# A change to a kernel

A Trainium2 kernel in raw Bass. Each change is traced through the code before it is run; then its result is given, and at the end why.

## The inputs

From the reference program:

~~~python
D_MODEL = 1024
BATCH = 1
SEQ = 512
DEPTH = 2
GRID_W = 64
CTX_LEN = 256
D_MIX = D_MODEL
HEAD_DIM = 64
POOL_GROUPS = 4
POOL_WINDOWS = (2, 4, 8, 16)
POOL_DIM = D_MIX // 4
POOL_GROUP_DIM = POOL_DIM // POOL_GROUPS
NA_HEADS = (D_MIX - POOL_DIM) // 2 // HEAD_DIM
NA_DIM = NA_HEADS * HEAD_DIM
NA_KH = 8
NA_KW = 16
RET_HEADS = (D_MIX - POOL_DIM - NA_DIM) // HEAD_DIM
RET_DIM = RET_HEADS * HEAD_DIM
RET_CHUNK = 128
D_FF = 2816
CONV_W = 3
ROPE_BASE = 10000.0
ROT_QUARTER = HEAD_DIM // 4
EPS = 1e-6
NEG_INF = -1e30
IN_SIZES = (POOL_DIM, NA_DIM, NA_DIM, NA_DIM, RET_DIM, RET_DIM, RET_DIM, RET_DIM)
IN_DIM = sum(IN_SIZES)
SPLIT_POINTS = tuple(int(s) for s in np.cumsum(IN_SIZES)[:-1])
DEPTH_2 = 1
MEM_TOKENS = 256
MLA_HEADS = 8
MLA_NOPE = 64
MLA_ROPE = 32
MLA_V = 64
MLA_Q_RANK = 256
MLA_KV_RANK = 128
Q_BLOCK = 128
HY_WIDTH = D_MODEL - MLA_HEADS * MLA_V
HY_ORDER = 2
HY_DIRS = 2
HY_BANDS = 16
HY_EMB = 1 + 2 * HY_BANDS
HY_FFN = 64
HY_TARGET = 1e-2
OFF_Q = 0
def setup_inputs(seed=0):
    out = dict(first_inputs(seed))
    for name, value in second_inputs(seed + 1).items():
        if name != "x":
            out[name + "_2"] = value
    return out
def setup_inputs(seed=0):
    import zlib
    import numpy as np
    out = dict(_drawn_inputs(seed))
    spreads = {}
    factors = {'norm1_g': 3.088,
     'na_rpb': 8.0,
     'ret_gn_g': 7.065,
     'norm2_g': 2.959,
     'conv_b': 2.903,
     'q_norm_g_2': 3.444,
     'hy_freq_2': 5.769,
     'attn_out_g_2': 3.779,
     'hy_out_g_2': 3.539,
     'cross_norm_g_2': 8.0,
     'mem_norm_g_2': 8.0,
     'ffn_norm_g_2': 2.827,
     'b_route_group_2': 23.953,
     'b_route_expert_2': 14.23,
     'final_norm_g_2': 7.795}
    for name, (base, spread) in spreads.items():
        noise = np.random.default_rng([zlib.crc32(name.encode()), seed]).standard_normal(out[name].shape)
        drawn = base * np.exp(spread * noise) if base else spread * noise
        out[name] = __import__('jax').numpy.asarray(drawn.astype(out[name].dtype))
    for name, factor in factors.items():
        out[name] = (out[name] * factor).astype(out[name].dtype)
    return out
~~~

## The kernel

This version passes the check below. Parts that the changes do not touch are left out, as marked.

~~~python
import contextlib
import math
import numpy as np
import concourse.bass as bass
from concourse import mybir
from concourse.alu_op_type import AluOpType as ALU
F32 = mybir.dt.float32
F32R = mybir.dt.float32r
ACT = mybir.ActivationFunctionType
AX = mybir.AxisListType.X
P = 128
D = 1024
KT = D // P
S = 512
CTX = 256
T = S + CTX
DEPTH = 2
# ... lines 18 to 20 left out
HEAD = 64
HEADS = 6
# ... lines 23 to 25 left out
STRIP = 2048
RING = 3
MLA_HEADS = 8
MEM_HEADS = 4
EXPERTS = 32
GROUPS = 4
SLOTS = 64
# ... lines 33 to 36 left out
POOL, NAQ, NAK, RQ, RK, GATE, NPX = 0, 2, 5, 8, 11, 14, 17
# ... lines 38 to 73 left out
WIDTH = [len(rows) // P * len(cols) for _, rows, cols in PLAN]
def pack_strip(matrix, rows, cols):
    a = matrix[rows][:, cols]
    a = a.reshape(len(rows) // P, P, len(cols)).transpose(1, 0, 2).reshape(P, -1)
    return a
class Columns:
    def __init__(self):
        self.at, self.n = {}, 0
    def add(self, name, count):
        self.at[name] = self.n
        self.n += count
    def __getitem__(self, name):
        return self.at[name]
# ... lines 87 to 93 stand in the diff
                      ("last_g", KT), ("hy_f", 4), ("w1", 64), ("w2", 64), ("route_b", 4 * 36)):
    VEC.add(_name, _count)
def tiles_of(v):
    return np.reshape(v, (-1, P)).T
def pack_vectors(x):
    out = np.zeros((P, VEC.n), np.float32)
    def put(name, a):
        out[:a.shape[0], VEC[name]:VEC[name] + a.shape[1]] = a
    for l in range(DEPTH):
        for name in ("b_mod", "norm1_g", "norm2_g", "conv_b", "pool_scale", "ret_gn_g"):
            put((name, l), tiles_of(x[name][l]))
# ... lines 105 to 110 stand in the diff
    for name, key in (("final_g", "final_g"), ("mix_g", "mix_norm_g_2"), ("q_g", "q_norm_g_2"),
                      ("kv_g", "kv_norm_g_2"), ("hy_cw", "hy_conv_w_2"), ("hy_cb", "hy_conv_b_2"),
                      ("attn_g", "attn_out_g_2"), ("hyout_g", "hy_out_g_2"), ("cross_g", "cross_norm_g_2"),
                      ("mem_g", "mem_norm_g_2"), ("ffn_g", "ffn_norm_g_2"), ("last_g", "final_norm_g_2")):
        put(name, tiles_of(x[key]))
    put("hy_f", np.stack([x["hy_b1_2"][0], x["hy_b2_2"][0], x["hy_freq_2"][0, 0], x["hy_freq_2"][0, 1]], axis=1))
    put("w1", x["hy_w1_2"][0])
    put("w2", x["hy_w2_2"][0])
    bias = np.concatenate([x["b_route_group_2"][0], x["b_route_expert_2"][0]])
    put("route_b", np.broadcast_to(np.tile(bias, 4), (P, 144)))
    return out
def constants():
    f = np.float64
    p = np.arange(P)[:, None]
    out = {}
    inv = np.zeros((P, 2, T), f)
    for g, w in enumerate(WINDOWS):
        for a, n in ((0, S), (S, CTX)):
            i = np.arange(n)
            inv[64 * (g % 2):64 * (g % 2) + 64, g // 2, a:a + n] = 1.0 / (np.clip(i - w // 2 + w, 0, n) - np.clip(i - w // 2, 0, n))
    out["pool"] = inv.reshape(P, -1)
    freq = 10000.0 ** (-np.arange(16) / 16.0)
    freq = freq.astype(np.float32)
    pos = np.arange(S)
    ang = np.stack([(pos // GRID_W).astype(np.float32)[None, :] * freq[:, None],
                    (pos % GRID_W).astype(np.float32)[None, :] * freq[:, None]]).astype(np.float32)
    within = np.arange(P) % 64
    axis, i = within // 32, within % 16
    a = ang[axis, i]
    swap = np.zeros((P, P), f)
    for q in range(P):
# ... lines 142 to 150 stand in the diff
    s96 = np.zeros((P, S), f)
    c96[64:96], s96[64:96] = np.cos(ang), np.sin(ang)
    swap = np.zeros((P, P), f)
    for q in range(64, 96):
        first = q < 80
        swap[q + 16 if first else q - 16, q] = -1.0 if first else 1.0
    out["rope96"] = np.concatenate([c96, s96, swap], axis=1)
    n, k = np.arange(S)[:, None], np.arange(S)[None, :]
    cos = np.cos(2 * np.pi * (n * k % NFFT) / NFFT)
    sin = np.sin(2 * np.pi * (n * k % NFFT) / NFFT)
    sin[:, 0] = 1.0 - 2.0 * (np.arange(S) % 2)
    def tiled(m):
        return m.reshape(4, P, S).transpose(1, 0, 2).reshape(P, 4 * S)
    out["dft"] = np.concatenate([tiled(cos), tiled(sin), tiled(sin.T)], axis=1)
# ... lines 165 to 178 left out
    earlier = p < np.arange(P)[None, :]
    slot = np.broadcast_to(SLOTS * np.arange(EXPERTS)[None, :], (P, EXPERTS))
# ... lines 181 to 200 left out
    for i, ((name, l), rows, cols) in enumerate(PLAN):
# ... lines 202 to 204 left out
    both = np.concatenate([x[name][0].reshape(EXPERTS, KT, P, 256) for name in ("w_gate_2", "w_up_2")], axis=3)
# ... lines 206 to 221 left out
        self.sem = nc.alloc_semaphore(name)
        self.base = self.n = 0
    def up(self, by=1):
        self.n += by
        return self.sem
    def at(self, k):
        return self.base + k
# ... lines 229 to 233 left out
def settle(engine, instruction, signal):
    instruction.then_inc(signal.up(), 1)
    engine.wait_ge(signal.sem, signal.now())
class Unit:
    def __init__(self, need, weight, tiles, partitions, width, rows=None):
        self.need, self.weight, self.tiles, self.rows = need, weight, tiles, rows
        self.partitions, self.width = partitions, width
def tiles_in(width, *areas):
    return [a[:, i * width:(i + 1) * width] for a in areas for i in range(a.shape[1] // width)]
def pieces(width):
    return [(a, min(a + 512, width)) for a in range(0, width, 512)]
# ... lines 245 to 258 left out
        for half in range(2):
# ... lines 260 to 278 left out
        b, vstep = self.b, self.b.sig("vector_step")
        dve.wait_ge(self.summed.sem, self.summed.at(self.count))
        ps = self.sums_ps[:, 0:4 * self.count].rearrange("p (m s) -> p m s", s=2)
# ... lines 282 to 292 left out
class Builder:
    def __init__(self, nc, t, out):
# ... lines 295 to 305 left out
        self.xn = alloc("xn", KT * T, twin=True)
# ... lines 307 to 315 left out
        self.ps = nc.alloc_psum_tensor("ps", [P, 4096], F32)[:, :]
        self.ident = self.base[:, 0:P]
# ... lines 318 to 321 left out
        self.earlier = self.base[:, 3 * P + 10:4 * P + 10]
# ... lines 323 to 330 left out
        self.landed = [nc.alloc_semaphore(f"strip_landed_{i}") for i in range(RING)]
        self.done = self.sig("product_done")
    def sig(self, name):
        if name not in self.signals:
            self.signals[name] = Signal(self.nc, name)
        return self.signals[name]
# ... lines 337 to 342 left out
    def v(self, name, i=0, n=1):
        a = VEC[name] + i
        return self.vec[:, a:a + n]
    def bank(self, b, width=512, rows=P, first=0):
        return self.ps[first:first + rows, b * 512:b * 512 + width]
    def load_strips(self, sp):
        until = min(len(self.freed_at) + RING, STRIPS)
        for i in range(self.issued, until):
            if i >= RING:
                sp.wait_ge(self.done.sem, self.freed_at[i - RING])
            slot = i % RING
            sp.dma_start(self.ring[:, slot * STRIP:slot * STRIP + WIDTH[i]],
                         self.t["stream"][i, :, 0:WIDTH[i]]).then_inc(self.landed[slot], 16)
        self.issued = until
    def strip(self, pe, i):
        pe.wait_ge(self.landed[i % RING], 16 * (i // RING + 1))
# ... lines 359 to 383 left out
    def load(self, items):
        landed = self.sig("inputs_landed")
        with self.stage() as block:
            @block.scalar
            def _(act):
                for dst, src in items:
                    act.dma_start(dst, src).then_inc(landed.up(16), 16)
                act.wait_ge(landed.sem, landed.now())
    def norm(self, dst, src, kt, width, segments, tmp, load=(), ahead=None):
# ... lines 393 to 395 left out
        scaled, shifted, vstep = self.sig("scaled"), self.sig("shifted"), self.sig("vector_step")
        landed = self.sig("inputs_landed")
# ... lines 398 to 513 left out
                def take(i):
                    dve.wait_ge(done.sem, ends[i])
                    finish(dve, i, place(i)).then_inc(taken.up(), 1)
# ... lines 517 to 533 left out
    def attention(self, heads, nq, width, depth, q, k, bias, v, outs, scale, tmp, modulation=None):
        nk = width // P
        scored, tk = self.sig("scored"), self.sig("max_taken")
        exped, normed, turned = self.sig("exponentials"), self.sig("normalised"), self.sig("turned")
        copied, valued, stored = self.sig("turned_copied"), self.sig("valued"), self.sig("stored")
        vstep, bias_in = self.sig("vector_step"), self.sig("bias_landed")
        n_out = len(outs(0))
        pbuf = [tmp[:, i * width:(i + 1) * width] for i in range(3)]
        at = 3 * width
# ... lines 543 to 552 left out
        with self.stage() as block:
            @block.tensor
            def _(pe):
                def scores(u):
                    h, i = divmod(u, nq)
                    if u >= score_buffers:
                        before = tk if bias else exped
                        pe.wait_ge(before.sem, before.at(u - score_buffers + 1))
                    for d in range(depth):
                        for a, b, keys in k(h)[d]:
                            mm = pe.matmul(spsum[u % score_buffers][:, a:b], q(h, i)[d], keys, start=d == 0, stop=d == depth - 1)
                    mm.then_inc(scored.up(), 1)
                def values(h):
                    pe.wait_ge(copied.sem, copied.at((h + 1) * nq))
                    for n in range(n_out):
                        m = h * n_out + n
                        if m >= len(opsum):
                            pe.wait_ge(stored.sem, stored.at(m - len(opsum) + 1))
                        dst = outs(h)[n]
                        r0, rows = dst.base_partition(), dst.shape[0]
                        for j in range(nk):
                            mm = pe.matmul(opsum[m % len(opsum)][r0:r0 + rows, 0:nq * P], v(h, j, n), pt[h % 2][:, j, :],
                                           start=j == 0, stop=j == nk - 1)
                        mm.then_inc(valued.up(), 1)
# ... lines 577 to 608 left out
            def _(dve):
                def top(u):
                    h, i = divmod(u, nq)
                    b = u % 4
                    dve.wait_ge(scored.sem, scored.at(u + 1))
                    src, s = spsum[u % score_buffers], scale
                    if bias:
                        if i == 0:
                            dve.wait_ge(bias_in.sem, bias_in.at(16 * (h + 1)))
                        if u >= 3:
                            dve.wait_ge(turned.sem, turned.at(u - 2))
# ... lines 620 to 631 left out
                def store(h):
                    for n in range(n_out):
                        m = h * n_out + n
                        dve.wait_ge(valued.sem, valued.at(m + 1))
                        dst = outs(h)[n]
                        r0, rows = dst.base_partition(), dst.shape[0]
                        dve.tensor_copy(dst, opsum[m % len(opsum)][r0:r0 + rows, 0:nq * P]).then_inc(stored.up(), 1)
# ... lines 639 to 650 left out
            def _(act):
                def exponentials(u):
                    b = u % 4
                    act.wait_ge(tk.sem, tk.at(u + 1))
                    if not bias and u >= 3:
                        act.wait_ge(turned.sem, turned.at(u - 2))
# ... lines 657 to 669 left out
    def _turn_copy(self, act, u, nq, nk, turned, copied, valued, n_out, pt, tpsum):
        h, i = divmod(u, nq)
        if i == 0 and h >= 2:
            act.wait_ge(valued.sem, valued.at((h - 1) * n_out))
        act.wait_ge(turned.sem, turned.at(u + 1))
        act.activation(pt[h % 2][:, :, i * P:(i + 1) * P], tpsum.rearrange("p (k q) -> p k q", k=nk), ACT.Copy).then_inc(copied.up(), 1)
    def start(self):
        landed, done = self.sig("inputs_landed"), self.sig("conditioned")
        zeroed = self.sig("zeroed")
        with self.stage() as block:
# ... lines 680 to 683 left out
            def _(act):
                for dst, src in ((self.vec, self.t["vectors"]), (self.base, self.t["base"])):
                    act.dma_start(dst, src).then_inc(landed.up(16), 16)
                act.dma_start(self.h, self.t["tokens"]).then_inc(self.sig("tokens_landed").up(16), 16)
                act.wait_ge(landed.sem, landed.now())
# ... lines 689 to 713 left out
    def segments(self, l, which, need_ctx=True):
# ... lines 715 to 719 left out
    def input_projection(self, l, need_ctx):
        xn = self.xn.rearrange("p (k t) -> p k t", k=KT)
        px = self.big[:, 0:NPX * T].rearrange("p (n t) -> p n t", n=NPX)
        pv = self.big[:, NPX * T:NPX * T + 6 * 768].rearrange("p (n c) -> p n c", n=6)
        self.px, self.pv = px, pv
# ... lines 725 to 739 left out
    def pooling(self, l, need_ctx):
        px, y = self.px, self.xn.rearrange("p (k t) -> p k t", k=KT)
# ... lines 742 to 745 left out
        width = lead + S + gap + CTX + lead
        buf = [[w[:, 2 * T + (5 * n + j) * width:2 * T + (5 * n + j + 1) * width] for j in range(5)] for n in range(2)]
        runs = [(0, S, lead), (S, T, lead + S + gap)] if need_ctx else [(0, S, lead)]
        landed = self.sig("inputs_landed")
        step, ready = [self.sig("pool_step"), self.sig("vector_step")], [self.sig("pooled_0"), self.sig("pooled_1")]
        done = self.sig("product_done")
        def windows(eng, n):
# ... lines 753 to 757 left out
            for level in range(2 + 2 * n):
                dst = buf[n][(level + 1) % 4]
                if level > 0:
                    src, half = buf[n][level % 4], 2 ** (level - 1)
# ... lines 762 to 769 left out
            for a, b, o in runs:
                eng.tensor_tensor(buf[n][4][:, a:b], buf[n][4][:, a:b], px[:, n, a:b], ALU.subtract).then_inc(ready[n].up(), 1)
        with self.stage() as block:
            @block.sync
            def _(sp):
                sp.dma_start(inv, self.t["pool"].rearrange("p (n t) -> p n t", n=2)).then_inc(landed.up(16), 16)
# ... lines 776 to 778 left out
            def _(pool):
                pool.wait_ge(landed.sem, landed.at(16))
                windows(pool, 0)
            @block.vector
            def _(dve):
                dve.wait_ge(landed.sem, landed.at(16))
# ... lines 785 to 788 left out
                        dve.tensor_scalar(y[:, n, a:b], self.ps[:, n * 1024 + a:n * 1024 + b], self.v(("pool_scale", l), n), None, ALU.mult)
            @block.tensor
            def _(pe):
                for n in range(2):
                    pe.wait_ge(ready[n].sem, ready[n].at(len(runs)))
# ... lines 794 to 799 left out
    def rotate(self):
        px = self.px
# ... lines 802 to 804 left out
    def _rotate(self, tiles, rows, table, tmp):
        r = slice(0, rows)
        cos, sin, swap = table[:, 0:S], table[:, S:2 * S], table[:, 2 * S:2 * S + P]
        done, turned, cosined = self.sig("product_done"), self.sig("sines_taken"), self.sig("cosines_taken")
        with self.stage() as block:
            @block.tensor
            def _(pe):
                for i, t in enumerate(tiles):
                    if i >= 8:
                        pe.wait_ge(turned.sem, turned.at(i - 7))
# ... lines 815 to 827 left out
    def neighbourhood(self, l):
        px, pv, y = self.px, self.pv, self.xn.rearrange("p (k t) -> p k t", k=KT)
        def rows(h):
            return slice(64 * (h % 2), 64 * (h % 2) + 64)
# ... lines 832 to 834 left out
        self.attention(
# ... lines 836 to 840 left out
            outs=lambda h: [y[rows(h), 2 + h // 2, 0:S]],
            scale=HEAD ** -0.5, tmp=self.work, modulation=modulation)
    def context_attention(self):
        px, pv, y = self.px, self.pv, self.xn.rearrange("p (k t) -> p k t", k=KT)
        def rows(h):
            return slice(64 * (h % 2), 64 * (h % 2) + 64)
        self.attention(
            HEADS, 2, CTX, 1,
            q=lambda h, i: [px[rows(h), NAQ + h // 2, S + i * P:S + (i + 1) * P]],
            k=lambda h: [[(0, CTX, px[rows(h), NAK + h // 2, S:T])]],
            bias=None,
            v=lambda h, j, n: pv[:, 4 + j, h * 64:(h + 1) * 64],
            outs=lambda h: [y[rows(h), 2 + h // 2, S:T]],
            scale=HEAD ** -0.5, tmp=self.work)
# ... lines 855 to 962 stand in the diff
        w = self.work
        sq = [w[:, i * T:i * T + width] for i in range(3)]
        rstd = [w[:, (3 + i) * T:(3 + i) * T + width] for i in range(3)]
        ga = [w[:, (6 + i) * T:(6 + i) * T + width] for i in range(3)]
        meant, centred, squared = self.sig("summed"), self.sig("centred"), self.sig("squared")
        varied, rooted, vstep, gated = self.sig("varied"), self.sig("rooted"), self.sig("vector_step"), self.sig("gated")
        with self.stage() as block:
            @block.tensor
            def _(pe):
                for i in range(3):
                    for a, b in pieces(width):
# ... lines 974 to 981 left out
            def _(act):
                for i in range(3):
                    act.activation(ga[i], px[:, GATE + i, 0:width], ACT.Silu).then_inc(gated.up(), 1)
# ... lines 985 to 1000 left out
                    settle(dve, dve.scalar_tensor_tensor(out=t, in0=t, scalar=self.v(("ret_gn_g", l), i), in1=rstd[i],
                                                         op0=ALU.mult, op1=ALU.mult), vstep)
                    dve.wait_ge(gated.sem, gated.at(i + 1))
                    settle(dve, dve.tensor_tensor(t, t, ga[i], ALU.mult), vstep)
    def output_projection(self, src, segments, residual):
        width = segments[-1][1]
        units = [Unit([m // 2], halves(m), range(KT), P, width) for m in range(KT)]
        def finish(eng, i, ps):
            for a, b, gate in segments:
                if gate is None:
                    ins = eng.tensor_tensor(residual(i)[:, a:b], ps[:, a:b], residual(i)[:, a:b], ALU.add)
                else:
                    ins = eng.scalar_tensor_tensor(out=residual(i)[:, a:b], in0=ps[:, a:b], scalar=gate(i), in1=residual(i)[:, a:b],
# ... lines 1014 to 1020 left out
    def ffn_up(self, l, need_ctx):
        xn = self.xn.rearrange("p (k t) -> p k t", k=KT)
        width = T if need_ctx else S
# ... lines 1024 to 1033 left out
        silued, zeroed, vstep, gated = self.sig("silued"), self.sig("zeroed"), self.sig("vector_step"), self.sig("gated")
# ... lines 1035 to 1042 left out
        def half(i, c):
            a = (first + i) % RING * STRIP
            slot = self.ring[:, a:a + STRIP]
            return [tiled(view)[:, :, c * P:(c + 1) * P] for view in (slot, self.rounded(slot))]
        cw = lambda j, t: self.v(("conv_w", l), j * 2 * FT + t)
        with self.stage() as block:
# ... lines 1049 to 1073 left out
            def _(act):
                act.wait_ge(zeroed.sem, zeroed.at(1))
                def high(i, c):
                    self.strip(act, first + i)
                    act.wait_ge(done.sem, done.at(2 * (i - 1) + c + 1))
                    act.activation(high_w[c], half(i, c)[0], ACT.Copy).then_inc(strip_high.up(), 1)
# ... lines 1080 to 1084 left out
                for i in range(FT):
                    for c in range(2):
# ... lines 1087 to 1089 left out
                        for a, b, o in runs:
                            ps = self.ps[:, (i % 2) * 2048 + c * 1024 + a:(i % 2) * 2048 + c * 1024 + b]
                            ins = act.activation(u[:, i % 2, c, o:o + b - a], ps, ACT.Copy)
                        ins.then_inc(copied.up(), 1)
# ... lines 1094 to 1128 left out
    def ffn_down(self, l, need_ctx):
        width = T if need_ctx else S
# ... lines 1131 to 1133 left out
        def finish(eng, i, ps):
            for a, b, gate in segments:
                ins = eng.scalar_tensor_tensor(out=self.h[:, i, a:b], in0=ps[:, a:b], scalar=gate(i), in1=self.h[:, i, a:b],
# ... lines 1137 to 1140 left out
    def layer(self, l):
        need_ctx = l < DEPTH - 1
        xn = self.xn.rearrange("p (k t) -> p k t", k=KT)
# ... lines 1144 to 1153 left out
        width = T if need_ctx else S
# ... lines 1155 to 1159 left out
    def xns(self, n, width, col=0):
# ... lines 1161 to 1167 left out
        settle(eng, eng.scalar_tensor_tensor(out=arg, in0=k, scalar=-two_pi_hi, in1=arg, op0=ALU.mult, op1=ALU.add), vstep)
        settle(eng, eng.scalar_tensor_tensor(out=arg, in0=k, scalar=-two_pi_lo, in1=arg, op0=ALU.mult, op1=ALU.add), vstep)
        top = float(np.nextafter(np.float32(math.pi), np.float32(0)))
        return eng.tensor_scalar(arg, arg, top, -top, ALU.min, ALU.max)
    def hyena_inputs(self):
        xn = self.xn
        return [(xn[:, 0:S + 4], self.t["hyena"]), (xn[0:65, 1024:3072], self.t["filter"]), (xn[:, 3072:5120], self.t["decay"]),
                (self.work[:, 0:6144], self.t["dft"])]
    def hyena_filters(self):
# ... lines 1177 to 1188 left out
        done, vstep, ready, sined = self.sig("product_done"), self.sig("vector_step"), self.sig("reduced"), self.sig("sined")
        with self.stage() as block:
# ... lines 1191 to 1196 left out
            def _(dve):
                dve.memset(h[1][64:65, :], 1.0)
                for i in range(2):
# ... lines 1200 to 1202 left out
                    self.sine(dve, h[i][r, :], k[r, :], vstep).then_inc(ready.up(), 1)
            @block.scalar
            def _(act):
                act.activation(decay, decay, ACT.Abs).then_inc(sined.up(), 1)
                for i in range(2):
                    act.wait_ge(ready.sem, ready.at(i + 1))
# ... lines 1209 to 1211 left out
        with self.stage() as block:
            @block.tensor
            def _(pe):
                for u, (t, c) in enumerate(units):
                    if u >= 8:
                        pe.wait_ge(multiplied.sem, multiplied.at(u - 7))
                    pe.matmul(self.bank(u % 8), h[1][0:65, t * P:(t + 1) * P], filt[0:65, c * S:(c + 1) * S], start=True, stop=True).then_inc(done.up(), 1)
# ... lines 1219 to 1272 left out
        xn = self.xns(KT, S)
# ... lines 1274 to 1288 left out
        done, vstep, conv, turned = self.sig("product_done"), self.sig("vector_step"), self.sig("convolved"), self.sig("turned")
# ... lines 1290 to 1395 left out
        table = self.work[:, 8192:9344]
# ... lines 1397 to 1423 left out
        def rows(h):
            return slice(64 * (h % 2), 64 * (h % 2) + 64)
# ... lines 1426 to 1435 left out
        xn = self.xns(KT, S)
# ... lines 1437 to 1440 left out
        keys, v, q, o = self.bigs(4096, KT, 256), self.bigs(6144, 2, D), self.bigs(8192, KT, S), self.bigs(12288, KT, S)
# ... lines 1442 to 1466 left out
        xn = self.xns(KT, S)
# ... lines 1468 to 1470 left out
        at = [0]
        def take(*dims):
            n = int(np.prod(dims))
            a = tmp[:, at[0]:at[0] + n]
            at[0] += n
            return a.rearrange("p (a b) -> p a b", a=dims[0]) if len(dims) > 1 else a
# ... lines 1477 to 1491 left out
        done, vstep, exped, ready = self.sig("product_done"), self.sig("vector_step"), self.sig("exponentials"), self.sig("argued")
        turned, copied, stored = self.sig("turned"), self.sig("copied"), self.sig("outputs_stored")
# ... lines 1494 to 1664 left out
        rows = self.big[:, 0:8192].rearrange("p (e t c) -> p e t c", e=2, t=4)
# ... lines 1666 to 1668 left out
        turned, summed, squared, rooted = self.sig("turned"), self.sig("summed"), self.sig("squared"), self.sig("rooted")
        vstep, ready, stored, landed = self.sig("vector_step"), self.sig("normalised"), self.sig("outputs_stored"), self.sig("inputs_landed")
        ps = [self.ps[:, t * D:(t + 1) * D] for t in range(4)]
# ... lines 1672 to 1709 left out
        xn = self.xns(KT, S)
# ... lines 1711 to 1723 left out
class DenseExperts:
    turns = EXPERTS // 2
    def __init__(self, b):
        self.b, nc = b, b.nc
        self.xn = b.xns(KT, S)
# ... lines 1729 to 1734 left out
        self.gu_landed = [nc.alloc_semaphore(f"dense_gate_up_landed_{i}") for i in range(2)]
        self.dn_landed = [nc.alloc_semaphore(f"dense_down_landed_{i}") for i in range(2)]
        self.comb_landed = [nc.alloc_semaphore(f"combine_landed_{i}") for i in range(2)]
        self.cleared = nc.alloc_semaphore("dense_shares_cleared")
        (self.up_done, self.silued, self.hidden_done, self.down_done, self.added, self.weighed) = (
            nc.alloc_semaphore("dense_" + n) for n in ("up_done", "silu_done", "hidden_done", "down_done", "added", "silu_weighed"))
# ... lines 1741 to 1750 left out
        for landed in self.b.sparse.gu_landed + self.b.sparse.dn_landed:
# ... lines 1752 to 1818 left out
class SparseExperts:
    turns = EXPERTS // 4
    def __init__(self, b):
# ... lines 1822 to 1828 left out
        self.rows = [ring[:, 8192:9216], ring[:, 9216:10240]]
# ... lines 1830 to 1834 left out
        self.gu_landed = [nc.alloc_semaphore(f"gate_up_landed_{i}") for i in range(4)]
        self.dn_landed = [nc.alloc_semaphore(f"down_landed_{i}") for i in range(4)]
        self.gathered = [nc.alloc_semaphore(f"rows_gathered_{i}") for i in range(2)]
        self.stored = [nc.alloc_semaphore(f"rows_stored_{i}") for i in range(2)]
# ... lines 1839 to 1846 left out
        dst, landed = ((self.gu_at, self.gu_landed), (self.dn_at, self.dn_landed))[part]
# ... lines 1848 to 1902 left out
        def turn(it, pair, first):
            n = it * 2 + pair + 1
            dve.wait_ge(self.silued, n)
            dve.tensor_tensor(self.hidden, b.bank(2)[:, 256:512], self.silu_t, ALU.mult).then_inc(self.hidden_done, 1)
            dve.wait_ge(self.hidden_turned, n)
            dve.tensor_copy(self.hidden_t.rearrange("p k s -> p (k s)"), b.bank(3)[:, 0:256]).then_inc(self.hidden_copied, 1)
            dve.wait_ge(self.down_done, n)
            if not first:
                dve.wait_ge(self.stored[pair], it * 16)
            dve.tensor_copy(self.result[pair], b.ps[:, 2048:3072]).then_inc(self.result_done, 1)
# ... lines 1913 to 1956 left out
~~~

## The check

Each version is built for the chip and then run in the instruction-level simulator with its race detector on. The run must end, and the outputs must be finite and agree with the reference within bounds. A version can fail by a data race, a semaphore race, a deadlock, NaN or inf, wrong values, a read of memory that it has not written, or a refusal by the build. The simulator fills memory that was never written with NaN and refuses most reads of bytes that still belong to an earlier tile. The race detector takes semaphore waits and drains, with what follows from them, as order. Queue order serves between TensorE's matmuls and transposes, except in the row-tile case below; on another engine it does not order a compute instruction's write after an earlier compute instruction's read, whatever the distance. It also counts as data races, when nothing orders them, two engines on one PSUM bank and 32-partition quadrant, reads included; two matmuls from different row tiles of one tiling mode into one bank and quadrant; and two Pool instructions in which different Q7 cores both read or both write the same 16 partitions, the cores being counted from each operand's start partition. A wait on an engine's compute instruction covers its earlier compute instructions. Most reads of SBUF or PSUM bytes last written under another tensor's name are refused, padding included.

## Change 1, to the kernel above

~~~diff
--- before.py
+++ after.py
@@ -87,7 +87,7 @@
 VEC = Columns()
 for _l in range(DEPTH):
     for _name, _count in (("b_mod", 48), ("norm1_g", KT), ("norm2_g", KT), ("conv_w", 6 * FT), ("conv_b", 2 * FT),
-                          ("pool_scale", 2), ("ret_gn_g", 3), ("decay_f", HEADS), ("decay_b", HEADS), ("pool_w", 128)):
+                          ("pool_scale", 2), ("ret_gn_g", 3), ("decay_f", HEADS), ("decay_b", HEADS), ("decay_pf", 3), ("decay_pb", 3), ("pool_w", 128)):
         VEC.add((_name, _l), _count)
 for _name, _count in (("c", 2 * KT), ("final_g", KT), ("mix_g", KT), ("q_g", 2), ("kv_g", 1), ("hy_cw", 36),
                       ("hy_cb", 12), ("attn_g", 4), ("hyout_g", 4), ("cross_g", KT), ("mem_g", KT), ("ffn_g", KT),
@@ -105,6 +105,8 @@
         put(("conv_w", l), tiles_of(x["conv_w"][l]))
         put(("decay_f", l), np.broadcast_to(x["ret_decay_fwd"][l], (P, HEADS)))
         put(("decay_b", l), np.broadcast_to(x["ret_decay_bwd"][l], (P, HEADS)))
+        for name, key in (("decay_pf", "ret_decay_fwd"), ("decay_pb", "ret_decay_bwd")):
+            put((name, l), np.repeat(x[key][l].reshape(3, 2), 64, axis=1).T)
         w = x["pool_w"][l].reshape(2, 2, 64, 64)
         put(("pool_w", l), w.transpose(1, 2, 0, 3).reshape(P, 128))
     put("c", np.stack([tiles_of(x["c"][0]), tiles_of(x["c_ctx"])], axis=2).reshape(P, 2 * KT))
@@ -142,9 +144,9 @@
         first = q % 32 < 16
         swap[q + 16 if first else q - 16, q] = -1.0 if first else 1.0
     out["rope"] = np.concatenate([np.cos(a), np.sin(a), swap], axis=1)
-    x = np.arange(896)[None, :] - 384 - p
-    y = np.arange(896)[None, :] - 128 - p
-    out["ramp"] = np.concatenate([np.maximum(x, 0), np.maximum(-x, 0), (x == 0), 256 + y[:, :640], 512 - y[:, :640]], axis=1)
+    i = np.arange(P)[None, :]
+    out["ramp"] = np.concatenate([np.maximum(i - p, 0), np.maximum(p - i, 0), i == p, np.broadcast_to(i + 1, (P, P)),
+                                  np.broadcast_to(P - i, (P, P)), P - 1 - p, p], axis=1)
     ang = (pos.astype(np.float32)[None, :] * freq[:, None]).astype(np.float32)
     ang = ang[np.arange(32) % 16]
     c96 = np.ones((P, S), f)
@@ -855,108 +857,200 @@
     def retention(self, l, need_ctx):
         px, pv, y = self.px, self.pv, self.xn.rearrange("p (k t) -> p k t", k=KT)
         w = self.work
-        ramps = w[:, 0:3968]
-        fwd, bwd, diag = (w[:, i * 896:(i + 1) * 896] for i in range(3))
-        cfwd, cbwd = w[:, 2688:3328], w[:, 3328:3968]
-        mask = [w[:, 3968 + i * 896:3968 + (i + 1) * 896] for i in range(2)]
-        cmask = [w[:, 5760 + i * 640:5760 + (i + 1) * 640] for i in range(2)]
-        arg, carg = w[:, 7040:7936], w[:, 7936:8576]
-        aw = [w[:, 8576 + i * T:8576 + (i + 1) * T] for i in range(3)]
+        at = [0]
+        def take(*dims):
+            n = int(np.prod(dims))
+            a = w[:, at[0]:at[0] + n]
+            at[0] += n
+            letters = "abc"[:len(dims)]
+            return a.rearrange(f"p ({' '.join(letters)}) -> p {' '.join(letters)}", **dict(zip(letters, dims))) if len(dims) > 1 else a
+        table = take(642)
+        fwd, bwd, diag, qramp = table[:, 0:P], table[:, P:2 * P], table[:, 2 * P:3 * P], (table[:, 3 * P:4 * P], table[:, 4 * P:5 * P])
+        kramp = (table[:, 640:641], table[:, 641:642])
+        at[0] = 644
+        mask, qtab = take(HEADS, P), take(2, 3, P)
+        kd, cd = take(2, HEADS), take(2, 3)
+        at[0] = 2208
+        state = take(2, 5, 192)
+        aw = [take(T) for _ in range(2)]
+        qd = [[take(T) for _ in range(2)] for _ in range(2)]
+        arg = aw[0].rearrange("p (h i) -> p h i", h=HEADS)
+        assert at[0] <= 10632
+        kt = [[self.xn[:, 5 * T + (2 * i + d) * 384:5 * T + (2 * i + d + 1) * 384] for d in range(2)] for i in range(2)]
         qw = T if need_ctx else S
-        keys = [(4, qw), (5, qw)] + [(j, S) for j in range(4)]
-        n = len(keys)
+        order = [4, 5, 0, 3, 1, 2]
         landed, vstep, argued = self.sig("inputs_landed"), self.sig("vector_step"), self.sig("argued")
         powered, masked, scored = self.sig("powered"), self.sig("masked"), self.sig("scored")
+        turned, decayed, updated = self.sig("turned"), self.sig("keys_decayed"), self.sig("state_updates")
+        carried, queried = self.sig("states_carried"), self.sig("queries_decayed")
         weighed, valued, stored = self.sig("weighed"), self.sig("valued"), self.sig("stored")
-        def rows(h):
-            return slice(64 * (h % 2), 64 * (h % 2) + 64)
-        sps = [self.ps[:, i * 1024:i * 1024 + T] for i in range(2)]
-        yps = [self.ps[:, 2048 + i * 1024:2048 + i * 1024 + T] for i in range(2)]
+        half = [slice(0, 64), slice(64, 128)]
+        def update(c, d, p):
+            a = c * 384 + d * 192 + p * 64
+            return self.ps[:, a:a + 64]
+        tps = [self.bank(5, 384), self.bank(6, 384)]
+        sps = [self.bank(5), self.bank(6)]
+        cps = [self.bank(7, 256), self.ps[:, 4 * 512 + 256:5 * 512]]
+        yps = [self.bank(0), self.bank(1)]
+        ycps = [self.bank(2, 256), self.bank(3, 256)]
+        chunks = [(c, c * P) for c in range(4)] + ([(4, S), (5, S + P)] if need_ctx else [])
         with self.stage() as block:
             @block.sync
             def _(sp):
-                sp.dma_start(ramps, self.t["ramp"]).then_inc(landed.up(16), 16)
+                sp.dma_start(table, self.t["ramp"]).then_inc(landed.up(16), 16)
             @block.tensor
             def _(pe):
-                def scores(u):
-                    h, j = divmod(u, n)
-                    tile, width = keys[j]
-                    if u >= 2:
-                        pe.wait_ge(weighed.sem, weighed.at(u - 1))
-                    a0 = tile * P
-                    for a, b in pieces(width):
-                        mm = pe.matmul(sps[u % 2][:, a:b], px[rows(h), RK + h // 2, a0:a0 + P], px[rows(h), RQ + h // 2, a:b],
-                                       start=True, stop=True)
+                def turn(n):
+                    c = order[n]
+                    if n >= 2:
+                        pe.wait_ge(decayed.sem, decayed.at(2 * (n - 1)))
+                    a = c * P if c < 4 else S + (c - 4) * P
+                    for p in range(3):
+                        mm = pe.transpose(tps[n % 2][:, p * P:(p + 1) * P], px[:, RK + p, a:a + P], self.ident)
+                    mm.then_inc(turned.up(), 1)
+                def updates(n):
+                    c = order[n]
+                    pe.wait_ge(decayed.sem, decayed.at(2 * (n + 1)))
+                    for d in range(2):
+                        if (c, d) in ((3, 0), (0, 1)):
+                            continue
+                        for p in range(3):
+                            for hh in range(2):
+                                h = 2 * p + hh
+                                mm = pe.matmul(update(c, d, p)[half[hh], :], kt[n % 2][d][:, h * 64:(h + 1) * 64],
+                                               pv[:, c, 384 + h * 64:384 + (h + 1) * 64], start=True, stop=True)
+                    mm.then_inc(updated.up(), 1)
+                def scores(p):
+                    if p == 0:
+                        pe.wait_ge(decayed.sem, decayed.at(12))
+                    else:
+                        pe.wait_ge(weighed.sem, weighed.at(2 * p))
+                    for c, a in chunks:
+                        for hh in range(2):
+                            out = sps[hh][:, a:a + P] if c < 4 else cps[hh][:, a - S:a - S + P]
+                            mm = pe.matmul(out, px[half[hh], RK + p, a:a + P], px[half[hh], RQ + p, a:a + P], start=True, stop=True)
                     mm.then_inc(scored.up(), 1)
+                def values(p):
+                    pe.wait_ge(weighed.sem, weighed.at(2 * (p + 1)))
+                    if p == 0:
+                        pe.wait_ge(carried.sem, carried.at(1))
+                    if p >= 2:
+                        pe.wait_ge(stored.sem, stored.at(p - 1))
+                    pe.wait_ge(queried.sem, queried.at(p + 1))
+                    def out(c, hh):
+                        return yps[p % 2][half[hh], c * P:(c + 1) * P] if c < 4 else ycps[p % 2][half[hh], (c - 4) * P:(c - 3) * P]
+                    for c, a in chunks:
+                        for hh in range(2):
+                            h = 2 * p + hh
+                            pe.matmul(out(c, hh), pv[:, c, 384 + h * 64:384 + (h + 1) * 64], aw[hh][:, a:a + P], start=c in (0, 4), stop=False)
+                    for c, a in chunks:
+                        for d in range(2):
+                            if (c, d) in ((4, 0), (5, 1)):
+                                continue
+                            for hh in range(2):
+                                slot = min(c, 4)
+                                last = d == 1 or c == 5
+                                mm = pe.matmul(out(c, hh), state[half[hh], d, slot, p * 64:(p + 1) * 64], qd[p % 2][d][half[hh], a:a + P],
+                                               start=False, stop=last)
+                    mm.then_inc(valued.up(), 1)
+                pe.wait_ge(landed.sem, landed.at(16))
+                turn(0)
+                for n in range(6):
+                    if n + 1 < 6:
+                        turn(n + 1)
+                    updates(n)
                 scores(0)
-                for u in range(HEADS * n):
-                    h, j = divmod(u, n)
-                    if u + 1 < HEADS * n:
-                        scores(u + 1)
-                    if j == 0 and h >= 2:
-                        pe.wait_ge(stored.sem, stored.at(h - 1))
-                    pe.wait_ge(weighed.sem, weighed.at(u + 1))
-                    tile, width = keys[j]
-                    for a, b in pieces(width):
-                        mm = pe.matmul(yps[h % 2][rows(h), a:b], pv[:, tile, 384 + h * 64:384 + (h + 1) * 64], aw[u % 3][:, a:b],
-                                       start=j == 0, stop=j == (n - 1 if a == 0 else 1))
-                    mm.then_inc(valued.up(), 1)
+                for p in range(3):
+                    values(p)
+                    if p + 1 < 3:
+                        scores(p + 1)
             @block.scalar
             def _(act):
                 act.wait_ge(landed.sem, landed.at(16))
-                for h in range(HEADS):
-                    if h >= 2:
-                        act.wait_ge(weighed.sem, weighed.at(n * (h - 1)))
-                    if h >= 1:
-                        act.wait_ge(masked.sem, masked.at(h))
-                    act.activation(cmask[h % 2], cfwd, ACT.Exp, scale=self.v(("decay_f", l), h)).then_inc(powered.up(), 1)
-                    act.activation(carg, cbwd, ACT.Exp, scale=self.v(("decay_b", l), h)).then_inc(powered.up(), 1)
-                    act.wait_ge(argued.sem, argued.at(h + 1))
-                    act.activation(mask[h % 2], arg, ACT.Exp).then_inc(powered.up(), 1)
+                for d, name in enumerate(("decay_f", "decay_b")):
+                    act.activation(kd[:, d, :], self.v((name, l), 0, HEADS), ACT.Exp, scale=kramp[d]).then_inc(powered.up(), 1)
+                for d, name in enumerate(("decay_pf", "decay_pb")):
+                    act.activation(cd[:, d, :], self.v((name, l), 0, 3), ACT.Exp, scale=float(P)).then_inc(powered.up(), 1)
+                act.wait_ge(argued.sem, argued.at(1))
+                act.activation(mask, arg, ACT.Exp).then_inc(powered.up(), 1)
+                for p in range(3):
+                    for d, name in enumerate(("decay_pf", "decay_pb")):
+                        act.activation(qtab[:, d, p, :], qramp[d], ACT.Exp, scale=self.v((name, l), p)).then_inc(powered.up(), 1)
             @block.gpsimd
             def _(pool):
-                pool.wait_ge(landed.sem, landed.at(16))
-                for h in range(HEADS):
-                    pool.wait_ge(powered.sem, powered.at(3 * h + 3))
-                    pool.tensor_tensor(cmask[h % 2], cmask[h % 2], carg, ALU.add)
-                    pool.tensor_tensor(mask[h % 2], mask[h % 2], diag, ALU.add).then_inc(masked.up(), 1)
+                pool.wait_ge(powered.sem, powered.at(5))
+                pool.tensor_tensor(mask, mask, diag.unsqueeze(1).to_broadcast([P, HEADS, P]), ALU.add).then_inc(masked.up(), 1)
+                for p in range(3):
+                    pool.wait_ge(powered.sem, powered.at(7 + 2 * p))
+                    if p >= 2:
+                        pool.wait_ge(valued.sem, valued.at(p - 1))
+                    n = qw // P
+                    for d in range(2):
+                        ins = pool.tensor_tensor(qd[p % 2][d][:, 0:qw].rearrange("p (c i) -> p c i", c=n),
+                                                 px[:, RQ + p, 0:qw].rearrange("p (c i) -> p c i", c=n),
+                                                 qtab[:, d, p, :].unsqueeze(1).to_broadcast([P, n, P]), ALU.mult)
+                    ins.then_inc(queried.up(), 1)
             @block.vector
             def _(dve):
                 dve.wait_ge(landed.sem, landed.at(16))
-                def arguments(h):
-                    if h >= 1:
-                        dve.wait_ge(powered.sem, powered.at(3 * h))
-                    settle(dve, dve.tensor_scalar(arg, fwd, self.v(("decay_f", l), h), None, ALU.mult), vstep)
-                    dve.scalar_tensor_tensor(out=arg, in0=bwd, scalar=self.v(("decay_b", l), h), in1=arg,
-                                             op0=ALU.mult, op1=ALU.add).then_inc(argued.up(), 1)
-                def store(h):
-                    dve.wait_ge(valued.sem, valued.at(n * (h + 1)))
-                    dve.tensor_copy(y[rows(h), 5 + h // 2, 0:qw], yps[h % 2][rows(h), 0:qw]).then_inc(stored.up(), 1)
-                arguments(0)
-                for u in range(HEADS * n):
-                    h, j = divmod(u, n)
-                    tile, width = keys[j]
-                    if j == 0:
-                        dve.wait_ge(masked.sem, masked.at(h + 1))
-                    dve.wait_ge(scored.sem, scored.at(u + 1))
-                    if u >= 3:
-                        dve.wait_ge(valued.sem, valued.at(u - 2))
-                    if j < 2:
-                        m = cmask[h % 2][:, 128 - 128 * j:128 - 128 * j + S]
-                    else:
-                        m = mask[h % 2][:, 384 - 128 * tile:384 - 128 * tile + S]
-                    ins = dve.scalar_tensor_tensor(out=aw[u % 3][:, 0:S], in0=sps[u % 2][:, 0:S], scalar=HEAD ** -0.5, in1=m,
-                                                   op0=ALU.mult, op1=ALU.mult)
-                    if width > S:
-                        m = mask[h % 2][:, 384 - 128 * j:384 - 128 * j + CTX]
-                        ins = dve.scalar_tensor_tensor(out=aw[u % 3][:, S:T], in0=sps[u % 2][:, S:T], scalar=HEAD ** -0.5, in1=m,
-                                                       op0=ALU.mult, op1=ALU.mult)
-                    ins.then_inc(weighed.up(), 1)
-                    if j == 0 and h + 1 < HEADS:
-                        arguments(h + 1)
-                    if j == 1 and h >= 1:
-                        store(h - 1)
-                store(HEADS - 1)
+                for h in range(HEADS):
+                    ins = dve.tensor_scalar(arg[:, h, :], fwd, self.v(("decay_f", l), h), None, ALU.mult)
+                settle(dve, ins, vstep)
+                for h in range(HEADS):
+                    ins = dve.scalar_tensor_tensor(out=arg[:, h, :], in0=bwd, scalar=self.v(("decay_b", l), h), in1=arg[:, h, :],
+                                                   op0=ALU.mult, op1=ALU.add)
+                ins.then_inc(argued.up(), 1)
+                dve.wait_ge(powered.sem, powered.at(2))
+                for n in range(6):
+                    dve.wait_ge(turned.sem, turned.at(n + 1))
+                    if n >= 2:
+                        dve.wait_ge(updated.sem, updated.at(n - 1))
+                    for d in range(2):
+                        dve.scalar_tensor_tensor(out=kt[n % 2][d].rearrange("p (h e) -> p h e", h=HEADS),
+                                                 in0=tps[n % 2].rearrange("p (h e) -> p h e", h=HEADS), scalar=HEAD ** -0.5,
+                                                 in1=kd[:, d, :].unsqueeze(2).to_broadcast([P, HEADS, 64]),
+                                                 op0=ALU.mult, op1=ALU.mult).then_inc(decayed.up(), 1)
+                dve.wait_ge(powered.sem, powered.at(4))
+                steps = [((4, 4, 4), (4, 4, 5)), ((0, 4, 5), (3, 4, 4)), ((1, 0, 0), (2, 3, 3)), ((2, 1, 1), (1, 2, 2)), ((3, 2, 2), (0, 1, 1))]
+                ready = [2, 2, 4, 6, 6]
+                for n, step in enumerate(steps):
+                    dve.wait_ge(updated.sem, updated.at(ready[n]))
+                    for d, (to, of, c) in enumerate(step):
+                        for p in range(3):
+                            s = slice(p * 64, (p + 1) * 64)
+                            if n == 0:
+                                ins = dve.tensor_copy(state[:, d, to, s], update(c, d, p))
+                            else:
+                                ins = dve.scalar_tensor_tensor(out=state[:, d, to, s], in0=state[:, d, of, s], scalar=cd[:, d, p:p + 1],
+                                                               in1=update(c, d, p), op0=ALU.mult, op1=ALU.add)
+                    if n < len(steps) - 1:
+                        settle(dve, ins, vstep)
+                ins.then_inc(carried.up(), 1)
+                dve.wait_ge(masked.sem, masked.at(1))
+                def store(p):
+                    dve.wait_ge(valued.sem, valued.at(p + 1))
+                    ins = dve.tensor_copy(y[:, 5 + p, 0:S], yps[p % 2])
+                    if need_ctx:
+                        ins = dve.tensor_copy(y[:, 5 + p, S:T], ycps[p % 2])
+                    ins.then_inc(stored.up(), 1)
+                for p in range(3):
+                    dve.wait_ge(scored.sem, scored.at(p + 1))
+                    if p >= 1:
+                        dve.wait_ge(valued.sem, valued.at(p))
+                    for hh in range(2):
+                        h = 2 * p + hh
+                        m = mask[:, h, :].unsqueeze(1)
+                        ins = dve.scalar_tensor_tensor(out=aw[hh][:, 0:S].rearrange("p (c i) -> p c i", c=4),
+                                                       in0=sps[hh].rearrange("p (c i) -> p c i", c=4), scalar=HEAD ** -0.5,
+                                                       in1=m.to_broadcast([P, 4, P]), op0=ALU.mult, op1=ALU.mult)
+                        if need_ctx:
+                            ins = dve.scalar_tensor_tensor(out=aw[hh][:, S:T].rearrange("p (c i) -> p c i", c=2),
+                                                           in0=cps[hh].rearrange("p (c i) -> p c i", c=2), scalar=HEAD ** -0.5,
+                                                           in1=m.to_broadcast([P, 2, P]), op0=ALU.mult, op1=ALU.mult)
+                        ins.then_inc(weighed.up(), 1)
+                    if p >= 1:
+                        store(p - 1)
+                store(2)
     def retention_output(self, l, need_ctx):
         px, y = self.px, self.xn.rearrange("p (k t) -> p k t", k=KT)
         width = T if need_ctx else S
~~~

### Trace

1. Hunks in order.
- VEC gains `decay_pf`, `decay_pb`, 3 columns each per layer.
- `pack_vectors` fills them: partition half `hh`, column p holds the decay of head 2p+hh.
- `ramp` shrinks to 5×128+2 = 642 columns.
- `retention` layout: new `work` views `table`, `mask`, `qtab`, `kd`, `cd`, `state`, `aw`, `qd`; `arg` aliases `aw[0]`; `kt` in `xn` from 5·T; PSUM `update` from column 0, `tps`/`sps` banks 5 and 6, `cps` bank 7 and upper bank 4, `yps` banks 0 and 1, `ycps` banks 2 and 3.
- TensorE: `turn`, `updates`, `scores`, `values`.
- ScalarE: 11 Exp activations on `powered`.
- Pool: mask plus diag, then `qd`.
- VectorE: `arg`, `kt`, state recurrence, `aw`, `store`.

2. Space. Columns of `work`: table 0-641, mask 644-1411, qtab 1412-2179, kd 2180-2191, cd 2192-2197, state 2208-4127, aw 4128-5663, qd 5664-8735. The old code reached 8576+2304 = 10880, so this fits. `kt` spans 3840-5375 of `xn`, whose width is 8·768 = 6144. It lies on `y[:, 5]` and `y[:, 6]`. Does `store(0)` overwrite it under a reader? `store(0)` waits `valued.at(1)`, a TensorE instruction after all `updates`. Closed. `update(c, d, p)` ends at 5·384+192+128+64 = 2304, which is where `cps[1]` starts (4·512+256). Each 64-column piece starts at a multiple of 64 and stays in one bank.

3. Counts. `powered`: kd 1-2, cd 3-4, mask 5, qtab 6-11. Pool waits 5, then 7, 9, 11: matches. `decayed` reaches 12, `updated` 6, `turned` 6, `weighed` 6, `valued` 3, `stored` 3, `queried` 3. TensorE order: turn0, turn1, updates0, turn2, updates1, and so on. `turn(2)` waits `decayed.at(2)`; VectorE n=2 waits `updated.at(1)`, issued before turn2. Last trip: n=5 waits `updated.at(4)`, from updates3, which needs `decayed.at(8)`. `values(2)` waits `stored.at(1)`, given by `store(0)` in trip p=1 after `valued.at(1)`. No cycle.

4. Turn phase. `turn(n)` writes bank 5+n%2 after `decayed.at(2(n-1))`, which covers both reads of trip n-2. `kt[n%2]` is rewritten after `updated.at(n-1)`, the reader of trip n-2. `scores(0)` reuses banks 5 and 6 after `decayed.at(12)`. All ordered.

5. State recurrence against `updates`. Banks by chunk: c0 0-383 (bank 0), c1 384-767 (0, 1), c2 768-1151 (1, 2), c3 1152-1535 (2), c4 1536-1919 (3), c5 1920-2303 (3, 4). Step 0 waits only `updated.at(2)`. It comes after the n=5 trip, which waited `updated.at(4)`, so only updates4 (c1) and updates5 (c2) can still be running, on banks 0, 1, 2. Steps 0 and 1 read c4 and c5, banks 3 and 4: disjoint. Step 2 is `((1, 0, 0), (2, 3, 3))` with `ready` 4. It reads `update(0, 0, p)`, columns 0-191, bank 0, and `update(3, 1, p)`, columns 1344-1535, bank 2, on all 128 partitions. updates4 writes c1 d0 at 384-511 in bank 0; updates5 writes c2 d1 at 1024-1151 in bank 2. Is there a wait between? VectorE has seen `updated` 4 only; the waits for 6 come at step 3. updates4 and updates5 wait only on `decayed`, which says nothing of step 2. The Trainium skill, "PSUM — Partial Sum Buffer", states that two engines on one bank and quadrant collide even at disjoint columns. This pair, TensorE write and VectorE read on banks 0 and 2, is unordered: a data race.

6. `scores(0)` against the recurrence. With `need_ctx` (layer 0), `scores(0)` writes `cps[1]`, columns 2304-2559 of bank 4, 128 partitions, after `decayed.at(12)` only. Steps 0 and 1 read `update(5, 1, p)` at 2112-2303 and `update(5, 0, 2)` at 2048-2111, also bank 4. The wait on `carried` sits in `values(0)`, after `scores(0)`. A second unordered pair on bank 4.

7. Row tiles in `scores`. hh=0 uses partitions 0-63 as operands and writes banks 5 and 7; hh=1 uses 64-127 and writes banks 6 and 4. Different row tiles, different banks. Across p, bank 5 always belongs to hh=0. Clean.

8. Row tiles in `values`. The state matmuls take `state[half[hh], ...]` and write `out(c, hh)` on `half[hh]`: row tile 0 writes quadrants 0-1, row tile 64 writes quadrants 2-3 of one bank. Different quadrants, so no conflict. Accumulation: `start=c in (0, 4)` clears the bank's bits on the two quadrants written; c=1..3 and c=5 write disjoint columns, find bits clear and overwrite. This is the first-matmul-only idiom of the same skill page. `values(0)` overwrites banks 0 and 2 after `carried.at(1)`, and `values(1)` banks 1 and 3 later still.

9. `arg` and `aw[0]`. ScalarE reads `arg` for `mask` (powered 5). VectorE writes `aw[0]` after `masked.at(1)`, and Pool waited `powered.at(5)` before that increment. Ordered through the chain. Later trips rewrite `aw` after `valued.at(p)`. The six in-place `arg` updates follow the `settle`.

10. Remaining operands. Pool touches SBUF only, all operands from partition 0. It reads `diag` after `powered.at(5)`, and ScalarE waited `landed` first. `qd[p%2]` is rewritten at p=2 after `valued.at(1)`. Each VectorE instruction takes at most one PSUM tensor input. State slots: each step writes slots not read in the same step, and `settle` separates steps; slots 0-4 are written for both directions (d0: 4, 0, 1, 2, 3; d1: 4, 3, 2, 1, 0). `store(p-1)` reads bank (p-1)%2 while `values(p)` writes bank p%2, and with context banks 2 and 3 likewise alternate. The names that the bytes of `xn`, allocated with `twin=True`, carry are left out.

11. Values. Slot 4 forward holds the c4 update for chunk 5; slot 0 is decay^128 times slot 4 plus c5; key ramp 127-p with query ramp i+1 gives distance 128+i-p. Backward mirrors this with p and 128-i. Consistent with the old ramps 256+y and 512-y.

12. Weighing. No build refusal, deadlock or unwritten read shows in the printed lines. Two PSUM bank conflicts have no semaphore between them on any schedule: bank 4 between `scores(0)` and recurrence steps 0-1 in layer 0, and banks 0 and 2 between updates4/updates5 and step 2. The forecast is that the run stops on a data race in layer 0's retention.

Verdict before the run: it fails with a data race (chance of passing: 5 in 100).

### Result

The version failed with a data race.

~~~text
PsumBankConflict: PSUM bank conflict (core 0): PE WRITE(ps) and the earlier DVE READ(ps) both use PSUM bank 4, partitions 0-31, and nothing orders them: the earlier instruction is DVE instruction #354 and engine PE is only synchronized with DVE instructions through #348.
Prior Instruction I-4079 : DVE TensorCopy out=[dt.float32@work_set+4064:[[10888, 128], [1, 64]]] in=[dt.float32@ps_set+2240:[[4096, 128], [1, 64]]]  update:S[vector_step]++1
Current Instruction I-3871 :  PE Matmult out=[dt.float32@ps_set+2304:[[4096, 128], [1, 128]]] in=[dt.float32@big_set+1137152:[[17664, 64], [1, 128]], dt.float32@big_set+1139456:[[17664, 64], [1, 128]]] start_tensor_calc=True stop_tensor_calc=True tile_size=(64, 128) tile_position=(64, 0) 
~~~

## Why change 1 failed

Another version passed the same check. Against the failing version (the hunks that bear on the fault; one other is left out):

~~~diff
--- before.py
+++ after.py
@@ -886,11 +886,11 @@
         weighed, valued, stored = self.sig("weighed"), self.sig("valued"), self.sig("stored")
         half = [slice(0, 64), slice(64, 128)]
         def update(c, d, p):
-            a = c * 384 + d * 192 + p * 64
+            a = c * 512 + d * 192 + p * 64
             return self.ps[:, a:a + 64]
-        tps = [self.bank(5, 384), self.bank(6, 384)]
-        sps = [self.bank(5), self.bank(6)]
-        cps = [self.bank(7, 256), self.ps[:, 4 * 512 + 256:5 * 512]]
+        tps = [self.bank(6, 384), self.bank(7, 384)]
+        sps = [self.bank(6), self.bank(7)]
+        cps = [self.bank(4, 256), self.bank(5, 256)]
         yps = [self.bank(0), self.bank(1)]
         ycps = [self.bank(2, 256), self.bank(3, 256)]
         chunks = [(c, c * P) for c in range(4)] + ([(4, S), (5, S + P)] if need_ctx else [])
@@ -926,6 +926,8 @@
                     else:
                         pe.wait_ge(weighed.sem, weighed.at(2 * p))
                     for c, a in chunks:
+                        if p == 0 and c == 4:
+                            pe.wait_ge(carried.sem, carried.at(2))
                         for hh in range(2):
                             out = sps[hh][:, a:a + P] if c < 4 else cps[hh][:, a - S:a - S + P]
                             mm = pe.matmul(out, px[half[hh], RK + p, a:a + P], px[half[hh], RQ + p, a:a + P], start=True, stop=True)
@@ -933,7 +935,7 @@
                 def values(p):
                     pe.wait_ge(weighed.sem, weighed.at(2 * (p + 1)))
                     if p == 0:
-                        pe.wait_ge(carried.sem, carried.at(1))
+                        pe.wait_ge(carried.sem, carried.at(5))
                     if p >= 2:
                         pe.wait_ge(stored.sem, stored.at(p - 1))
                     pe.wait_ge(queried.sem, queried.at(p + 1))
@@ -1023,9 +1025,7 @@
                             else:
                                 ins = dve.scalar_tensor_tensor(out=state[:, d, to, s], in0=state[:, d, of, s], scalar=cd[:, d, p:p + 1],
                                                                in1=update(c, d, p), op0=ALU.mult, op1=ALU.add)
-                    if n < len(steps) - 1:
-                        settle(dve, ins, vstep)
-                ins.then_inc(carried.up(), 1)
+                    settle(dve, ins, carried)
                 dve.wait_ge(masked.sem, masked.at(1))
                 def store(p):
                     dve.wait_ge(valued.sem, valued.at(p + 1))
~~~

In layer 0, where `need_ctx` holds, `update(5, 1, p)` starts at 5·384+192+64p = 2112, 2176, 2240, all in bank 4 (columns 2048-2559). `cps[1]` is `self.ps[:, 4 * 512 + 256:5 * 512]`, from 2304 in the same bank. Recurrence step 0 copies `update(5, 1, 2)`: this is I-4079, reading `ps_set+2240`. In `scores(0)`, the matmul for c=4, hh=1 writes 2304-2431: this is I-3871. TensorE's last wait on VectorE is `decayed.at(12)`, likely #348, and step 0's six copies follow it up to #354. The wait on `carried` comes only in `values(0)`.

The rule is in the message and in the Trainium skill, "PSUM — Partial Sum Buffer": two engines on one bank and quadrant must be ordered, even at disjoint columns. That page reports error 1004 and wrong read data on trn2 when such accesses overlap, so a chip is exposed too (not run).

The passing version cures it. `settle(dve, ins, carried)` now counts every step, and `scores(0)` waits `carried.at(2)` before c=4, after steps 0 and 1, the only recurrence readers of chunks 4 and 5. `cps` then overwrites banks 4 and 5 safely, and `values(0)` waits `carried.at(5)`. The stride `c * 512` gives each chunk its own bank, which also removes the unordered pair on banks 0 and 2.

The trace in hindsight. Step 6 decided it: `scores(0)` writes `cps[1]` in bank 4 after `decayed.at(12)` only, while step 0 reads `update(5, 1, p)` at 2112-2303. The message names that pair, with p=2 at 2240.

Step 5's second fault, updates4 and updates5 against step 2 on banks 0 and 2, is not in the message. It follows from the code but was not run alone. The passing version does not have it: step 2 reads banks 0 and 3, while updates4 and updates5 write banks 1 and 2. Step 10 left the names on `xn` open for lack of lines. The printed hunks of the passing version do not move `kt`, but one hunk is left out, so the printed lines do not settle the point.

To carry over. When PSUM regions are packed at a stride that is not 512 fp32 columns, or a bank is split between two uses, map every region to its bank. Then check that each TensorE write is ordered by a semaphore against every VectorE read of that bank and quadrant, disjoint columns included.
